# A change to a kernel

A Trainium2 kernel in raw Bass. Each change is traced through the code before it is run; then its result is given, and at the end why.

## The inputs

From the reference program:

~~~python
D_MODEL = 1024
BATCH = 1
SEQ = 128
DEPTH = 2
DEC_BATCH = 1
DEC_SEQ = 512
PAST_LEN = 128
GRID_W = 64
EPS = 1e-6
F_MIN = 1e-20
CHUNK = 64
H_A = 8
DK_A = 128
DV_A = D_MODEL // H_A
F_A = H_A * DK_A
DVT_A = H_A * DV_A
HGRN_IN = F_A + DVT_A + F_A + F_A + DVT_A
H_B = 4
DK_B = D_MODEL // 2 // H_B
DV_B = D_MODEL // H_B
KT_B = H_B * DK_B
DVT_B = H_B * DV_B
QKV_B = 2 * KT_B + DVT_B
GLA_RANK = 16
GATE_NORM = 16.0
CONV_K = 3
GLA_IN = QKV_B + DVT_B + 2 * GLA_RANK
P_HEADS = 8
N_KEYS = 128
N_EXPERTS = N_KEYS * N_KEYS
P_TOPK = 16
P_QDIM = 256
P_HALF = P_QDIM // 2
PEER_CHUNK = 128
N_A = (DEPTH + 1) // 2
N_B = DEPTH // 2
kernel_name = "hybrid_hgrn2_gla_peer_diffusion_step"
f32 = jnp.float32
_drawn_inputs = setup_inputs
def setup_inputs(seed: int = 0) -> dict:
    key = jax.random.key(seed)
    ks = jax.random.split(key, 26)
    nrm = lambda k, shape, s: jax.random.normal(k, shape, jnp.float32) * s
    return {
        "x_prompt": nrm(ks[0], (BATCH, SEQ, D_MODEL), 1.0),
        "x_sample": nrm(ks[1], (DEC_BATCH, DEC_SEQ, D_MODEL), 1.0),
        "state_hgrn": nrm(ks[2], (DEC_BATCH, N_A, 2, H_A, DK_A, DV_A), 0.5),
        "state_gla": nrm(ks[3], (DEC_BATCH, N_B, 2, H_B, DK_B, DV_B), 1.0),
        "c": nrm(ks[4], (DEC_BATCH, D_MODEL), 1.0),
        "c_ctx": nrm(ks[5], (D_MODEL,), 1.0),
        "ada_w": nrm(ks[6], (DEPTH, D_MODEL, 6 * D_MODEL), 0.5 * D_MODEL ** -0.5),
        "ada_b": nrm(ks[7], (DEPTH, 6 * D_MODEL), 0.02),
        "norm1_w": 1.0 + nrm(ks[8], (DEPTH, D_MODEL), 0.02),
        "norm2_w": 1.0 + nrm(ks[9], (DEPTH, D_MODEL), 0.02),
        "final_norm_w": 1.0 + nrm(ks[10], (D_MODEL,), 0.02),
        "hgrn_w_in": nrm(ks[11], (N_A, D_MODEL, HGRN_IN), D_MODEL ** -0.5),
        "hgrn_lb": nrm(ks[12], (N_A, 2, F_A), 0.5),
        "hgrn_gnorm_w": 1.0 + nrm(ks[13], (N_A, DV_A), 0.02),
        "hgrn_w_out": nrm(ks[14], (N_A, DVT_A, D_MODEL), DVT_A ** -0.5),
        "gla_w_in": nrm(ks[15], (N_B, D_MODEL, GLA_IN), D_MODEL ** -0.5),
        "gla_conv_w": nrm(ks[16], (N_B, CONV_K, CONV_K, QKV_B), 1.0 / CONV_K),
        "gla_w_gate": nrm(ks[17], (N_B, 2, GLA_RANK, KT_B), GLA_RANK ** -0.5),
        "gla_b_gate": nrm(ks[18], (N_B, 2, KT_B), 0.1),
        "gla_gnorm_w": 1.0 + nrm(ks[19], (N_B, DV_B), 0.02),
        "gla_w_out": nrm(ks[20], (N_B, DVT_B, D_MODEL), DVT_B ** -0.5),
        "peer_w_q": nrm(ks[21], (DEPTH, D_MODEL, P_HEADS * P_QDIM), D_MODEL ** -0.5),
        "peer_keys": nrm(ks[22], (DEPTH, P_HEADS, 2, N_KEYS, P_HALF), P_HALF ** -0.5),
        "peer_u": nrm(ks[23], (DEPTH, N_EXPERTS, D_MODEL), D_MODEL ** -0.5),
        "peer_v": nrm(ks[24], (DEPTH, N_EXPERTS, D_MODEL), 0.5),
    }
def setup_inputs(seed=0):
    import zlib
    import numpy as np
    out = dict(_drawn_inputs(seed))
    spreads = {}
    factors = {'state_hgrn': 8.0,
     'state_gla': 5.08,
     'norm2_w': 3.202,
     'final_norm_w': 2.923,
     'hgrn_gnorm_w': 5.205,
     'gla_gnorm_w': 8.0}
    for name, (base, spread) in spreads.items():
        noise = np.random.default_rng([zlib.crc32(name.encode()), seed]).standard_normal(out[name].shape)
        drawn = base * np.exp(spread * noise) if base else spread * noise
        out[name] = __import__('jax').numpy.asarray(drawn.astype(out[name].dtype))
    for name, factor in factors.items():
        out[name] = (out[name] * factor).astype(out[name].dtype)
    return out
~~~

## The kernel

This version passes the check below. Parts that the changes do not touch are left out, as marked.

~~~python
import numpy as np
from contextlib import ExitStack
import concourse.bass as bass
from concourse import mybir
F32 = mybir.dt.float32
F32R = mybir.dt.float32r
BF16 = mybir.dt.bfloat16
U32 = mybir.dt.uint32
U16 = mybir.dt.uint16
I32 = mybir.dt.int32
ALU = mybir.AluOpType
ACT = mybir.ActivationFunctionType
AX = mybir.AxisListType
P = 128
D = 1024
DC = D // P
TS, TC = 512, 128
T = TS + TC
NT = T // P
# ... lines 20 to 22 left out
EPS = 1e-6
# ... lines 24 to 35 left out
RING = 8
VEC = {}
# ... lines 38 to 47 left out
def alone(eng, passed):
    eng.sem_inc(passed, 1)
def halves():
    return [(0, slice(0, HALF)), (1, slice(HALF, T))]
def parts():
    return [(0, slice(0, TS)), (1, slice(TS, T))]
class Mixer:
    def __init__(self, kind):
        self.gla = kind == "gla"
        self.heads = 4 if self.gla else 8
        self.dv = D // self.heads
# ... lines 59 to 127 left out
def setup(nc, a, c, x_sp, x_saved):
# ... lines 129 to 132 left out
    with ExitStack() as s:
# ... lines 134 to 151 left out
        sq = [sb(f"sq{i}", [P, T]) for i in range(2)]
# ... lines 153 to 157 left out
        ada_mm, row_out, row_turned, mod_done, iot, sig, rows_z, squared, gathered = (sem(n) for n in
# ... lines 159 to 180 left out
        def _(pool):
# ... lines 182 to 199 left out
            for k in range(1, DC):
                pool.wait_ge(squared, k + 1)
# ... lines 202 to 222 left out
        def _(dve):
# ... lines 224 to 263 left out
            NCB = NB // P
            def add_bias(n):
                l, at = n // NBL, n % NBL * NCB
                bias = c["vec"][:, VEC["ada_b"] + 48 * l + at:VEC["ada_b"] + 48 * l + at + NCB]
                dve.wait_ge(row_turned, n + 1)
                nc.vector.tensor_tensor(c["mod"][:, l, at:at + NCB, :], pc[n % 2][:, :, :],
                                        bias.unsqueeze(2).to_broadcast([P, NCB, 2]), ALU.add).then_inc(mod_done, 1)
# ... lines 271 to 283 left out
        def _(act):
# ... lines 285 to 297 left out
            def square(k):
                if k >= 3:
                    act.wait_ge(gathered, k - 2)
                act.activation(sq[k % 2][:, :] if k else c["acc"][:, :], xT[:, k, :], ACT.Square).then_inc(squared, 1)
# ... lines 302 to 319 left out
                    last = nc.tensor.transpose(pt[g % 2][:, 0, :], rows[:, g, :], c["ident"][:, :])
# ... lines 321 to 352 left out
class Norm:
# ... lines 354 to 356 left out
        self.spread = [spread_s[:, t, :] for t in range(NT - 1)] + [spread_c]
        self.by = [spread_s.rearrange("p t n -> p (t n)"), spread_c]
        self.w0 = VEC["norm2" if which else "norm1"] + 8 * layer
        self.sh, self.sc = 24 * which, 24 * which + 8
        self.inv = c["inv"][:, 0:NT]
        self.summed, self.inverted, self.rooted, self.spread_done, self.y_done, self.hi_done, self.lo_done = (
            sem(n) for n in ("n_summed", "n_inverted", "n_rooted", "n_spread_done", "n_y_done", "n_hi_done",
                             "n_lo_done"))
    def tensor(self, pe):
# ... lines 366 to 369 left out
        last.then_inc(self.summed, 1)
        pe.wait_ge(self.rooted, 1)
        for t in range(NT):
            last = nc.tensor.matmul(self.spread[t], self.inv[:, t:t + 1].to_broadcast([P, P]), c["ident"][:, :],
                                    start=True, stop=True)
        last.then_inc(self.spread_done, 1)
    def root(self, act):
        act.wait_ge(self.inverted, 1)
        act.activation(self.inv, self.inv, ACT.Sqrt).then_inc(self.rooted, 1)
    def high(self, act, k):
        act.wait_ge(self.y_done, k + 1)
        for v, cols in parts():
            last = act.activation(self.h_hi[:, k, cols], self.y[k % 3][:, cols], ACT.Identity,
                                  bias=self.c["mod"][:, self.layer, self.sh + k, v:v + 1])
        last.then_inc(self.hi_done, 1)
    def vector(self, dve):
        nc, c = self.nc, self.c
        dve.wait_ge(self.summed, 1)
# ... lines 388 to 390 left out
        dve.drain().then_inc(self.inverted, 1)
# ... lines 392 to 418 left out
        for i, cols in halves():
# ... lines 420 to 430 left out
def mixer(nc, a, c, mx, h_hi, h_lo, weights, out, layer, x_saved):
    oT = c["x"]
    NV, DV, NCH, TURNS, H = mx.nv, mx.dv, mx.nch, mx.turns, mx.heads
    w_in = a["gla_w_in" if mx.gla else "hgrn_w_in"][0].rearrange("(k p) n -> p k n", p=P)
    s0 = a["state_gla" if mx.gla else "state_hgrn"][0, 0]
    s_new = out[3 if mx.gla else 2][0, 0]
    w_out = a["gla_w_out" if mx.gla else "hgrn_w_out"][0].rearrange("(k p) n -> p k n", p=P)
    gw = VEC["gla_g" if mx.gla else "hgrn_g"]
    w_raw, w_hi, w_lo = weights
    L, E = len(mx.late), len(mx.early)
    KEY_TURNS = [(g, [(g + n, d, t) for n, (d, t) in enumerate(tiles)]) for g, tiles in (
        (0, [(0, 0), (0, 1), (0, 2), (0, 3)]), (4, [(0, 4), (1, 0), (1, 1), (1, 2)]), (8, [(1, 3), (1, 4)]))]
    VALUES = NT * NV
    VALUE_TURNS = [list(range(n, min(n + 4, VALUES))) for n in range(0, VALUES, 4)]
    NG = len(KEY_TURNS) + len(VALUE_TURNS)
    KVR = 4 // NV
    WITH_STATE = [(0, 0), (0, 1), (0, 2), (0, 4), (1, 3), (1, 2), (1, 1), (1, 4)]
    tag = "gla" if mx.gla else "hgrn"
    UNIT_G = 1.0 / 16.0 if mx.gla else 1.0
    STEPS = [1, 2, 4, 8, 16, 32, 64]
    FINE_AT = [5 * P + n * NF * FINE for n in range(2)] + [8 * P + n * NF * FINE for n in range(3)]
    with ExitStack() as s:
        sb = lambda n, sh, dt=F32: s.enter_context(nc.sbuf_tensor(f"{n}_{tag}", sh, dt))
        sem = stage_semaphores(nc, s, f"_{tag}")
        ps = lambda n, sh: s.enter_context(nc.psum_tensor(f"{n}_{tag}", sh, F32))
        zc = sb("zc", [P, 2, T])
        k2 = sb("k2", [P, 2, T]) if mx.gla else None
# ... lines 458 to 461 left out
        v = sb("v", [P, NV, T])
        og = sb("og", [P, NV, T])
# ... lines 464 to 467 left out
        S = sb("S", [P, 2, NT, DV])
        pp = [ps(f"pp{i}", [P, 512]) for i in range(2)]
        pS = ps("pS", [P, 12 * P])
        pT = ps("pT", [P, 4, P])
        pX = ps("pX", [P, 4, P])
        pO = ps("pO", [P, 4, P])
# ... lines 474 to 484 stand in the diff
        kept = [sem(f"kept{d}") for d in range(2)]
        w_loaded = [sem(f"w_loaded{i}") for i in range(2)]
        if mx.gla:
            wg = sb("wg", [P, 2, P])
            lowT = sb("lowT", [P, T])
            wg_in, wg_zero, conv_done, v_ready, sig_done, kd_done, ln_done, logs_done = (sem(n) for n in (
                "wg_in", "wg_zero", "conv_done", "v_ready", "sig_done", "kd_done", "ln_done", "logs_done"))
        block = s.enter_context(nc.Block())
# ... lines 493 to 499 stand in the diff
        per_buf = [len([j for j in range(NCH) if j % 2 == b]) for b in range(2)]
        early_buf = [len([j for j in range(L, NCH) if j % 2 == b]) for b in range(2)]
        ODD = NCH % 2
# ... lines 503 to 505 left out
        def column(h, j):
            _, col0, step = mx.chunks[j]
            return h * step + (col0 + (step if j >= L else 0))
# ... lines 509 to 514 left out
        def w_out_made(b):
            return (H - 1) * NCH + (PRE + E + L + b + 1)
        def w_out_loaded(b):
            return loaded_value(H - 1, L - 2 + b) + 16
        def turn_of(j):
            return j
        def halves_done(h, turn, i):
            return h * (2 * TURNS) + (2 * (PRE + TURNS - L + turn) + i + 1)
        def before(h, j):
            if j >= 2 and not (isinstance(h, int) and h == -1 and j - 2 < L):
                return 0, j - 2
            if isinstance(h, int) and h == -1:
# ... lines 527 to 564 left out
        def out_slot(t):
            if t < 3:
                return (pO, pX, pT)[t][:, 0:NV, :]
            first = (0, 8 * P)[t - 3]
            return pS[:, first:first + NV * P].rearrange("p (v t) -> p v t", t=P)
        def tap_ap(h, y, x, tap0):
            n = 3 * y + x
            first = (VEC["conv"] + 16 * n if n < 8 else VEC["conv8"]) + tap0[0]
            return c["vec"][:, bass.ds(h * tap0[1] + first, 1)]
        @block.sync
        def _(sp):
# ... lines 576 to 585 left out
            def head(h, final):
                sp.wait_ge(o_done, h * NT + 1)
                alone(sp, sp_passed)
                sp.wait_ge(s_out, h * 32 + 32)
                sp.dma_start(S[:, 0, 0, :], s0[0][bass.ds(h, 1)].rearrange("o p v -> p (o v)")).then_inc(s_in, 16)
                sp.dma_start(S[:, 1, 3, :], s0[1][bass.ds(h, 1)].rearrange("o p v -> p (o v)")).then_inc(s_in, 16)
# ... lines 592 to 598 left out
                if final:
                    for b in range(2):
                        sp.wait_ge(*lo_done(h, L - 2 + b))
# ... lines 602 to 606 left out
                for d in range(2):
                    sp.dma_start(s_new[d][bass.ds(h, 1)].rearrange("o p v -> p (o v)"), S[:, d, 4, :]) \
                        .then_inc(s_out, 16)
            sp.sem_inc(s_out, 32)
# ... lines 611 to 621 left out
            sp.wait_ge(s_out, 32 * H + 32)
        @block.gpsimd
        def _(pool):
            def lo(h, j):
                pool.wait_ge(w_hi_done, chunks_done(h, j))
                b = j % 2
                pool.tensor_tensor(w_lo[b][:, :, :], w_raw[b][:, :, :], w_hi[b][:, :, :].bitcast(F32),
                                   ALU.subtract).then_inc(lo_done(h, j)[0], 1)
            def head(h, final):
                for n in range(NV):
                    pool.wait_ge(gate_in, h * NV + (n + 1))
                    pool.tensor_tensor(og[:, n, :], og[:, n, :], sig_og, ALU.mult).then_inc(gate_done, 1)
# ... lines 634 to 658 left out
        def _(act):
# ... lines 660 to 672 left out
            def copy(dst, turn, h, func=ACT.Copy, bias=None, which=BOTH):
                for i in which:
                    cols = halves()[i][1]
# ... lines 676 to 679 left out
                    act.activation(dst[:, cols], pp[i][:, 0:HALF], func, **kw).then_inc(copied, 1)
            def value_chunk(h, n, which=BOTH):
                for i in which:
                    cols = halves()[i][1]
# ... lines 684 to 686 left out
                    act.activation(zc[:, n, cols], pp[i][:, 0:HALF], ACT.Copy).then_inc(copied, 1)
# ... lines 688 to 701 left out
            def decays(h):
# ... lines 703 to 713 left out
                act.activation(zc[:, 1, :], zc[:, 0, :], ACT.Sigmoid).then_inc(q_sig_done, 1)
# ... lines 715 to 720 left out
                for d in range(2):
                    act.activation(run[:, 1 + 2 * d, :], run[:, 1 + 2 * d, :], ACT.Identity,
                                   scale=c["oml"][:, bass.ds(h + 8 * d, 1)])
                act.drain().then_inc(qk_ready, 1)
            def decay_exp(h):
                act.wait_ge(logs_done, h + 1)
                act.activation(f2[:, :, :], g2[:, :, :], ACT.Exp, scale=UNIT_G).then_inc(f_ready, 1)
# ... lines 728 to 732 left out
            def turned_copies(h, g0, groups):
                for i, (first, n) in enumerate(groups):
                    g = g0 + i
                    act.wait_ge(turned, h * NG + (g + 1))
                    act.activation(tt[:, first:first + n, :], turned_bank(g)[:, 0:n, :], ACT.Copy).then_inc(turned_out, 1)
            def turned_keys(h):
                turned_copies(h, 0, [(first, len(tiles)) for first, tiles in KEY_TURNS])
            def turned_values(h):
                turned_copies(h, len(KEY_TURNS), [(10 + tiles[0], len(tiles)) for tiles in VALUE_TURNS])
            def output_gates(h, n, final, which=BOTH):
                if 0 in which:
                    if n:
                        act.wait_ge(gate_done, h * NV + n)
                    elif not (isinstance(h, int) and h == 0):
                        act.wait_ge(gated, h)
                for i in which:
                    cols = halves()[i][1]
                    act.wait_ge(proj, halves_done(h, NV + n, i))
                    act.activation(sig_og[:, cols], pp[i][:, 0:HALF], ACT.Sigmoid)
                    last = act.activation(og[:, n, cols], pp[i][:, 0:HALF], ACT.Copy)
                    last.then_inc(copied, 1)
                if 1 in which:
                    act.drain().then_inc(gate_in, 1)
                    next_hi(h, NV + n, final)
            def squares(h):
                act.drain()
                for n in range(NV):
# ... lines 760 to 768 stand in the diff
                if mx.gla:
                    convolved = [k2[:, 0, :], k2[:, 1, :], v[:, 0, :], v[:, 1, :]]
                    def sig(j):
# ... lines 772 to 779 left out
                    act.activation(kd, run[:, 1, :], ACT.Copy, scale=2.0).then_inc(kd_done, 1)
# ... lines 781 to 783 left out
                    value_chunk(h, 1, (0,))
                    keep(h, 2, 4)
                    value_chunk(h, 1, (1,))
                    next_hi(h, 1, final)
# ... lines 788 to 798 stand in the diff
                    if not final:
                        early(h, 0)
                    turned_values(h)
                    if not final:
# ... lines 803 to 806 left out
                else:
# ... lines 808 to 815 left out
                        early(h, 0, (0,))
                    if not first_of(h):
                        roots(h - 1)
                    keep(h, 5, 7)
# ... lines 820 to 827 stand in the diff
                        early(h, 2)
                        decays(h + 1)
                for t in range(NT):
                    act.wait_ge(o_done, h * NT + (1 + t + 1))
                    act.activation(oT[:, bass.ds(h * NV, NV), t * P:(t + 1) * P], out_slot(t), ACT.Copy) \
                        .then_inc(o_out, 1)
                    if t == 2 and mx.gla and not final:
                        decay_exp(h + 1)
                squares(h)
                if final:
                    for b in range(2):
                        act.wait_ge(w_loaded[b], w_out_loaded(b))
                        act.wait_ge(proj, halves_done(h, L - 2 + b, 1))
                        act.activation(w_hi[b][:, :, :], w_raw[b][:, :, :], ACT.Copy).then_inc(w_hi_done, 1)
                    roots(h)
            act.sem_inc(o_out, 1)
            nm.root(act)
            if mx.gla:
                act.wait_ge(w_loaded[0], 16)
                act.activation(w_hi[0][:, :, :], w_raw[0][:, :, :], ACT.Copy).then_inc(w_hi_done, 1)
            else:
                hi(-1, L)
            for k in range(DC):
                nm.high(act, k)
                if k == 2 and not mx.gla:
                    hi(-1, L + 1)
            act.wait_ge(x_saved, 16 * layer + 16)
            if mx.gla:
                for i, cols in halves():
                    act.wait_ge(proj, i + 1)
                    act.activation(lowT[:, cols], pp[i][:, 0:HALF], ACT.Copy).then_inc(copied, 1)
                hi(-1, L)
                hi(-1, L + 1)
# ... lines 861 to 863 left out
            if mx.gla:
# ... lines 865 to 870 left out
        def _(dve):
# ... lines 872 to 876 left out
            def conv(h, j0, half):
# ... lines 878 to 883 left out
                for y, x in taps[4 * half:4 * half + 4]:
                    r0, r1 = max(0, 1 - y), min(ROWS, ROWS + 1 - y)
                    w0, w1 = max(0, 1 - x), min(GRID_W, GRID_W + 1 - x)
                    for j in pair:
# ... lines 888 to 890 left out
                        if y == 1:
                            u0, u1 = TS + max(0, 1 - x), TS + min(TC, TC + 1 - x)
                            nc.vector.scalar_tensor_tensor(dst[:, u0:u1], zsl[:, u0 + x - 1:u1 + x - 1],
                                                           tap_ap(h, y, x, where[j]), dst[:, u0:u1], ALU.mult, ALU.add)
                        nc.vector.scalar_tensor_tensor(
                            gd[:, r0:r1, w0:w1], gz[:, r0 + y - 1:r1 + y - 1, w0 + x - 1:w1 + x - 1],
                            tap_ap(h, y, x, where[j]), gd[:, r0:r1, w0:w1], ALU.mult, ALU.add)
# ... lines 898 to 905 left out
            def lo(h, j, final):
                if j < L or not final:
                    b = j % 2
                    dve.wait_ge(w_hi_done, chunks_done(h, j))
                    nc.vector.tensor_sub(w_lo[b][:, :, :], w_raw[b][:, :, :], w_hi[b][:, :, :].bitcast(F32)) \
                        .then_inc(lo_dve, 1)
            def head(h, final):
                def silu(j):
                    dve.wait_ge(sig_done, h * 4 + (j + 1))
                    return nc.vector.scalar_tensor_tensor(dests[j], convolved[j], scales[j], g2[:, j % 2, :],
                                                          ALU.mult, ALU.mult)
# ... lines 917 to 919 left out
                def gate(h):
                    dve.wait_ge(squared, h * NV + NV)
                    dve.wait_ge(gate_done, h * NV + NV)
                    alone(dve, dve_passed)
                    for n in range(NV):
                        o = oT[:, bass.ds(h * NV + n, 1), :].rearrange("p o t -> p (o t)")
                        last = nc.vector.scalar_tensor_tensor(o, o, c["vec"][:, gw + n:gw + n + 1], og[:, n, :],
# ... lines 927 to 939 stand in the diff
                        pairs = tots[s][:, :, :].rearrange("p d (n h) -> p d n h", h=2)
                        nc.vector.tensor_mul(tots[s + 1][:, :, :], pairs[:, :, :, 0], pairs[:, :, :, 1])
                        for d in range(2):
                            dve.wait_ge(kept[d], h * len(STEPS) + (s + 1))
# ... lines 944 to 946 left out
                dve.wait_ge(o_done, h * NT + 1)
                if mx.gla:
# ... lines 949 to 952 left out
                    decayed_queries()
                    double(0, 2)
                    lo(h, 2, final)
                    if not first:
# ... lines 957 to 969 stand in the diff
                    dve.drain().then_inc(v_ready, 1)
                else:
                    dve.wait_ge(q_sig_done, h + 1)
                    nc.vector.tensor_mul(q, zc[:, 0, :], zc[:, 1, :])
# ... lines 974 to 979 left out
                    double(0, 1)
                    lo(h, 2, final)
                    if not first:
# ... lines 983 to 992 stand in the diff
                    fine = pS[:, FINE_AT[t0]:FINE_AT[t1 - 1] + NF * FINE].rearrange("p (t l j) -> p t l j", l=NF, j=FINE)
                    nc.vector.tensor_mul(fm[:, t0:t1], fine, c["fine_mask"][:, :, :].unsqueeze(1)
                                         .to_broadcast([P, t1 - t0, NF, FINE]))
                dve.drain()
                nc.vector.tensor_reduce(near[:, :, :], fm.rearrange("p t l j -> p t j l"), AX.X, ALU.add)
                dve.drain()
                nc.vector.tensor_copy(am[:, :, :].rearrange("p t (b j) -> p t b j", j=FINE),
                                      near[:, :, :].unsqueeze(2).to_broadcast([P, NT, P // FINE, FINE]))
                dve.drain()
                nc.vector.copy_predicated(am[:, :, :].rearrange("p t j -> p (t j)"),
                                          c["coarse_mask"][:, :, :].rearrange("p t j -> p (t j)").bitcast(U16),
                                          pS[:, 0:NT * P]).then_inc(masked, 1)
                dve.wait_ge(s_in, h * 32 + 32)
                for i, (d, t) in enumerate(WITH_STATE):
                    dve.wait_ge(kv, h * 8 + (i // KVR + 1) * KVR)
                    r = (i % KVR) * NV
                    update = (pX, pO)[i // KVR % 2][:, r:r + NV, :].rearrange("p a b -> p (a b)")
                    if t == NT - 1:
                        nc.vector.tensor_copy(S[:, d, t, :], update)
                    else:
                        nxt = t + 1 if d == 0 else t - 1
                        nc.vector.scalar_tensor_tensor(S[:, d, nxt, :], S[:, d, t, :], ebl[:, d, t:t + 1],
                                                       update, ALU.mult, ALU.add)
# ... lines 1016 to 1021 stand in the diff
                    dve.wait_ge(w_hi_done, chunks_done(h + 1, 0))
                    nc.vector.tensor_sub(w_lo[0][:, :, :], w_raw[0][:, :, :], w_hi[0][:, :, :].bitcast(F32)) \
                        .then_inc(lo_first, 1)
                if mx.gla and not final:
                    dve.wait_ge(copied, halves_done(h, L + 1, 1))
# ... lines 1027 to 1030 left out
            if mx.gla:
                dve.wait_ge(copied, halves_done(-1, L + 1, 1))
# ... lines 1033 to 1040 left out
        def _(pe):
            pe.sem_inc(o_done, 1)
            def free(h, turn, i):
                if not (isinstance(h, int) and h == -1 and PRE == 0 and turn == L):
                    pe.wait_ge(copied, halves_done(h, turn - 1, i))
            def project(h, j):
                pe.wait_ge(*lo_done(h, j))
                for i, cols in halves():
                    free(h, j, i)
                    split_product(nc, pp[i][:, 0:HALF], w_hi[j % 2], w_lo[j % 2], h_hi, h_lo, cols).then_inc(proj, 1)
            def project_early(h, j0):
                for j in range(j0, NCH):
                    project(h, j)
                if mx.gla:
                    pe.wait_ge(wg_in, h * 32 + 64)
                    for d in range(2):
                        for i, cols in halves():
                            free(h, NCH + d, i)
                            nc.tensor.matmul(pp[i][:, 0:HALF], wg[96:128, d, :], lowT[96:128, cols],
# ... lines 1060 to 1081 stand in the diff
                    for r, src in enumerate(tiles):
                        last = nc.tensor.transpose(turned_bank(g)[:, r, :], src, c["ident"][:, :])
                    last.then_inc(turned, 1)
                def turn_values():
                    if mx.gla:
                        pe.wait_ge(v_ready, h + 1)
                    for i, tiles in enumerate(VALUE_TURNS):
                        turn(len(KEY_TURNS) + i, [v[:, n % NV, n // NV * P:(n // NV + 1) * P] for n in tiles])
                def level_scores(t, l):
                    if l < 3:
                        blocks = ([(64 * b, 64 - 64 * b, 64) for b in range(2)], [(64 * b, 64 * b, 64) for b in range(2)],
                                  [(32 * b, 32 * b, 32) for b in range(4)])[l]
                        for r, col, n in blocks:
                            nc.tensor.matmul(pS[r:r + n, t * P + col:t * P + col + n], ex[:, 1, l, t * P + r:t * P + r + n],
# ... lines 1096 to 1098 left out
                def near_scores(t, slot, keys, queries):
                    at = FINE_AT[t] + slot * FINE
                    for r in range(0, P, FINE):
                        tok = slice(t * P + r, t * P + r + FINE)
                        last = nc.tensor.matmul(pS[r:r + FINE, at:at + FINE], keys[:, tok], queries[:, tok],
                                                start=True, stop=True)
                    return last
                pe.wait_ge(o_out, h * NT + 1)
                for d in range(2):
                    pe.wait_ge(run_at[d], h * (len(STEPS) + 1) + (len(STEPS) + 1))
                for g, (first, tiles) in enumerate(KEY_TURNS):
                    turn(g, [run[:, 1 + 2 * d, t * P:(t + 1) * P] for _, d, t in tiles])
                if not mx.gla:
                    turn_values()
# ... lines 1113 to 1119 stand in the diff
                    for t in range(NT):
                        level_scores(t, l)
                for l in range(3, NL):
                    for t in range(NT):
                        level_scores(t, l)
                for t in range(NT):
                    last = near_scores(t, NF - 1, kd, q)
                last.then_inc(att, 1)
                if mx.gla:
                    turn_values()
                pe.wait_ge(turned_out, h * NG + NG)
                for i, (d, t) in enumerate(WITH_STATE):
                    if i >= 2 * KVR and i % KVR == 0:
                        pe.wait_ge(s_done, h * 8 + (i - KVR))
                    r = (i % KVR) * NV
                    nc.tensor.matmul((pX, pO)[i // KVR % 2][:, r:r + NV, :], tt[:, d * NT + t, :],
                                     tt[:, 10 + t * NV:10 + t * NV + NV, :], start=True, stop=True).then_inc(kv, 1)
                if not final:
                    project_early(h, L + 1 if mx.gla else L + 2)
                pe.wait_ge(masked, h + 2)
                pe.wait_ge(s_done, h * 8 + 8)
                for t in range(NT):
                    tok = slice(t * P, (t + 1) * P)
                    for vv in range(NV):
                        terms = [(tt[:, 10 + t * NV + vv, :], am[:, t, :])]
                        if t < NT - 1:
                            terms += [(S[:, d, t, vv * P:(vv + 1) * P], run[:, 2 * d, tok]) for d in range(2)]
                        for n, (lhsT, rhs) in enumerate(terms):
                            last = nc.tensor.matmul(out_slot(t)[:, vv, :], lhsT, rhs, start=(n == 0),
                                                    stop=(n == len(terms) - 1))
                    last.then_inc(o_done, 1)
# ... lines 1151 to 1156 stand in the diff
            if mx.gla:
                project(-1, L)
            project_early(-1, L + 1)
            head(0, False)
# ... lines 1161 to 1163 left out
def mix_out(nc, a, c, mx, h_hi, h_lo, weights, x_sp, layer):
    AHEAD = 2
    w_out = a["gla_w_out" if mx.gla else "hgrn_w_out"][0].rearrange("(k p) n -> p k n", p=P)
    w_raw, w_hi, w_lo = weights
    oT = c["x"]
    with ExitStack() as s:
        sb = lambda n, sh, dt=F32: s.enter_context(nc.sbuf_tensor(f"{n}_mo{layer}", sh, dt))
        sem = stage_semaphores(nc, s, f"_mo{layer}")
        ps = lambda n, sh: s.enter_context(nc.psum_tensor(f"{n}_mo{layer}", sh, F32))
        x = sb("x", [P, DC, T])
        sq = sb("sq", [P, DC, T])
        pp = [[ps(f"pp{j}_{i}", [P, 512]) for i in range(2)] for j in range(AHEAD)]
        hi_done, lo_done, w_hi_done, w_lo_done, proj, added, x_ready, squared, x_in = (sem(n) for n in (
            "hi_done", "lo_done", "w_hi_done", "w_lo_done", "proj", "added", "x_ready", "squared", "x_in"))
# ... lines 1178 to 1195 left out
        def _(act):
# ... lines 1197 to 1200 left out
            def square(k):
                act.wait_ge(x_ready, k + 1)
                act.activation(sq[:, k, :] if k else c["acc"][:, :], c["x"][:, k, :], ACT.Square).then_inc(squared, 1)
# ... lines 1204 to 1234 left out
        def _(dve):
# ... lines 1236 to 1239 left out
            def gather(k):
                dve.wait_ge(squared, k + 1)
# ... lines 1242 to 1258 left out
def retrieve(nc, a, c, h_hi, h_lo, chosen, layer):
# ... lines 1260 to 1263 left out
    with ExitStack() as s:
        sb = lambda n, sh, dt=F32: s.enter_context(nc.sbuf_tensor(f"{n}_re{layer}", sh, dt))
        sem = stage_semaphores(nc, s, f"_re{layer}")
        ps = lambda n, sh: s.enter_context(nc.psum_tensor(f"{n}_re{layer}", sh, F32))
# ... lines 1268 to 1282 left out
        pS = [ps(f"pS{i}", [P, 8, P]) for i in range(2)]
# ... lines 1284 to 1288 left out
        dve_passed = sem("dve_passed")
# ... lines 1290 to 1304 left out
        nm = Norm(nc, c, h_hi, h_lo, layer, 1, sem, y, pS[0][:, 0, 0:NT], pS[1][:, 0:4, :], pS[1][:, 4, :])
# ... lines 1306 to 1343 left out
        def _(act):
# ... lines 1345 to 1350 left out
            def copies(h, b):
# ... lines 1352 to 1354 left out
                for i, cols in halves():
                    act.wait_ge(proj, h * 4 + (4 + 2 * b + i + 1))
                    act.activation(qT[b][:, cols], pq[i][:, 0:HALF], ACT.Copy).then_inc(q_out, 1)
# ... lines 1358 to 1396 left out
        def _(pe):
# ... lines 1398 to 1400 left out
            def project(h, b, turns=True):
                pe.wait_ge(k_loaded[b], h * 16 + 16)
                pe.wait_ge(k_out, h * 2 + (1 + b))
                nc.tensor.transpose(pk[:, :], kraw[b][:, :], c["ident"][:, :]).then_inc(k_turned, 1)
                pe.wait_ge(w_lo_done, h * 2 + (2 + b + 1))
                for i, cols in halves():
                    if i == 1 and turns:
                        turn_row(h - 1, b)
                    pe.wait_ge(q_out, h * 4 + (1 + 2 * b + i))
                    split_product(nc, pq[i][:, 0:HALF], w_hi[b], w_lo[b], h_hi, h_lo, cols).then_inc(proj, 1)
# ... lines 1411 to 1420 left out
            nc.tensor.transpose(pk[:, :], kraw[0][:, :], c["ident"][:, :]).then_inc(k_turned, 1)
# ... lines 1422 to 1454 left out
        def _(dve):
# ... lines 1456 to 1470 left out
            with dve.Fori(0, PH) as h:
# ... lines 1472 to 1476 left out
                for rows, n, at in ((slice(0, 4), 16, 0), (slice(4, 8), 4, 64), (slice(8, 16), 1, 80)):
                    r = rows.stop - rows.start
                    first = top[:, 0, :, rows].unsqueeze(3).to_broadcast([P, NT, r, n])
# ... lines 1480 to 1490 left out
            if later:
                dve.wait_ge(mod_done, 2 * PH)
                bias = c["vec"][:, VEC["ada_b"] + 48 * (layer + 1):VEC["ada_b"] + 48 * (layer + 2)]
# ... lines 1494 to 1496 left out
def route(nc, c, chosen, gates_dram, ctx_index, ctx_gate, layer):
    UNIT = 8
    RING = 4
# ... lines 1500 to 1504 left out
    with ExitStack() as s:
        sb = lambda n, sh, dt=F32: s.enter_context(nc.sbuf_tensor(f"{n}_ro{layer}", sh, dt))
        sem = stage_semaphores(nc, s, f"_ro{layer}")
        ps = lambda n, sh: s.enter_context(nc.psum_tensor(f"{n}_ro{layer}", sh, F32))
# ... lines 1509 to 1526 left out
        first = [sb(f"first{i}", [P, UNIT, P]) for i in range(RING)]
# ... lines 1528 to 1532 left out
        iot, iota_up, sub_done, exp_done, ranked, gated, tr, tr_out, spread, taken, collected, found_out, keyed = (
            sem(n) for n in ("iot", "iota_up", "sub_done", "exp_done", "ranked", "gated", "tr", "tr_out", "spread",
# ... lines 1535 to 1546 left out
        def _(pool):
# ... lines 1548 to 1550 left out
            with pool.Fori(0, PER // RING) as i:
                for b in range(RING):
                    pool.wait_ge(first_hot, i * RING + (b + 1))
                    gate = gateT[:, bass.ds(i * (RING * UNIT) + b * UNIT, UNIT)]
                    pool.tensor_tensor(first[b][:, :, :], first[b][:, :, :],
                                       gate.unsqueeze(2).to_broadcast([P, UNIT, P]), ALU.mult).then_inc(weighed, 1)
        @block.vector
        def _(dve):
# ... lines 1559 to 1584 left out
            dve.drain().then_inc(gated, 1)
            def look_up(g):
                t0, t1 = groups[g]
                for n in range(LOOK):
# ... lines 1589 to 1591 left out
                    dve.wait_ge(spread, g * LOOK + n + 1)
                    if n >= 4:
                        dve.wait_ge(collected, g * LOOK + n - 3)
                    nc.vector.scalar_tensor_tensor(picked[n % 4][:, 0:t1 - t0], rankT[:, l, t0:t1], float(r),
                                                   bb[n % 2][:, 0:t1 - t0], ALU.is_equal, ALU.mult).then_inc(taken, 1)
# ... lines 1597 to 1600 left out
            with dve.Fori(0, PER // RING) as i:
                for b in range(RING):
                    dve.wait_ge(mm, i * RING + (b + 1))
                    hots(first[b], 0, i, b).then_inc(first_hot, 1)
# ... lines 1605 to 1620 left out
        def _(pe):
            pe.sem_inc(mm, RING)
            def turn(dst, src):
                return nc.tensor.transpose(dst, src, c["ident"][:, :])
# ... lines 1625 to 1642 left out
            pe.wait_ge(gated, 1)
# ... lines 1644 to 1647 left out
            def look_up(g):
                t0, t1 = groups[g]
                w = slice(0, t1 - t0)
                def spread_key(n):
                    if n >= 2:
                        pe.wait_ge(taken, g * LOOK + n - 1)
                    nc.tensor.matmul(bb[n % 2][:, w], sel[:, n % TOPK, :], keyT[:, n // TOPK, t0:t1],
                                     start=True, stop=True).then_inc(spread, 1)
# ... lines 1656 to 1688 left out
        def _(act):
# ... lines 1690 to 1726 left out
            for n in range(TD // STORE):
# ... lines 1728 to 1730 left out
                with act.Fori(0, PER_STORE // RING) as i:
# ... lines 1732 to 1734 left out
                    for b in range(RING):
# ... lines 1736 to 1738 left out
                        if b == 0:
                            distances(i, n, 1)
                            act.drain()
                            act.activation(second[OWN][:, :, :], second[OWN][:, :, :], ACT.Relu, scale=-1.0,
                                           bias=c["one"][:, 0:1]).then_inc(second_act, 1)
# ... lines 1744 to 1753 left out
def experts(nc, a, c, h_hi, h_lo, x_sp, gates_dram, ctx_index, ctx_gate, layer, x_saved):
# ... lines 1755 to 1761 left out
    with ExitStack() as s:
        sb = lambda n, sh, dt=F32: s.enter_context(nc.sbuf_tensor(f"{n}_ex{layer}", sh, dt))
        sem = stage_semaphores(nc, s, f"_ex{layer}")
        ps = lambda n, sh: s.enter_context(nc.psum_tensor(f"{n}_ex{layer}", sh, F32))
# ... lines 1766 to 1784 left out
        py = [ps(f"py{i}", [P, HALF_D]) for i in range(NB)]
# ... lines 1786 to 1789 left out
        squared, gathered, x_added, h_turned, h_read, row_free, rows_dotted, rows_gelu, rows_done, y_act, y_dve, y_turned = (
            sem(n) for n in ("squared", "gathered", "x_added", "h_turned", "h_read", "row_free", "rows_dotted",
# ... lines 1792 to 1823 left out
        def _(pool):
# ... lines 1825 to 1835 left out
            for k in range(1, DC):
                pool.wait_ge(squared, k + 1)
                if k >= 2:
                    pool.wait_ge(gathered, k - 1)
                pool.tensor_tensor(c["acc"][:, :], c["acc"][:, :], rows[k % 2][:, 0:T], ALU.add).then_inc(gathered, 1)
        @block.scalar
        def _(act):
# ... lines 1843 to 1874 left out
            for k in range(DC):
# ... lines 1876 to 1878 left out
                act.activation(rows[k % 2][:, 0:T] if k else c["acc"][:, :], xT[:, k, :], ACT.Square).then_inc(squared, 1)
        @block.vector
        def _(dve):
# ... lines 1882 to 1892 left out
            def gathered(i, j, of_v):
# ... lines 1894 to 1897 left out
                if of_v:
                    nc.vector.scalar_tensor_tensor(row_acc[g][:, :], rows[j][:, :], factor[:, j:j + 1],
                                                   row_acc[g][:, :], ALU.mult, ALU.add).then_inc(row_free, 1)
                else:
                    nc.vector.tensor_tensor_reduce(rows[j][:, :], rows[j][:, :], h_row[g][:, :], 1.0, 0.0,
                                                   ALU.mult, ALU.add, accum_out=dots[:, j:j + 1]).then_inc(row_free, 1)
# ... lines 1904 to 2012 left out
                last_ = nc.tensor.transpose(pT[:, k, :], u_raw[0][:, k * P:(k + 1) * P], c["ident"][:, :])
# ... lines 2014 to 2033 left out
                    last_ = nc.tensor.transpose(dst, src[:, k * P:(k + 1) * P], c["ident"][:, :])
                last_.then_inc(y_turned, 1)
def finish(nc, c, out):
    with ExitStack() as s:
        sb = lambda n, sh, dt=F32: s.enter_context(nc.sbuf_tensor(f"{n}_fi", sh, dt))
        sem = stage_semaphores(nc, s, f"_fi")
        ps = lambda n, sh: s.enter_context(nc.psum_tensor(f"{n}_fi", sh, F32))
        x, inv = c["x"], c["inv"][:, 0:NT]
# ... lines 2042 to 2044 left out
        weighed, summed, inverted, rooted, tr, out_a, out_d, stored = (sem(n) for n in
# ... lines 2046 to 2056 left out
        def _(pe):
# ... lines 2058 to 2060 left out
            last.then_inc(summed, 1)
# ... lines 2062 to 2070 left out
        def _(act):
            act.wait_ge(inverted, 1)
            act.activation(inv, inv, ACT.Sqrt)
            act.drain().then_inc(rooted, 1)
            for t in range(NT):
                act.wait_ge(tr, 2 * t + 1)
                act.activation(y[:, t, 0:512], pt[2 * t % 4][:, :, :].rearrange("p a b -> p (a b)"), ACT.Copy,
                               scale=inv[:, t:t + 1]).then_inc(out_a, 1)
        @block.vector
        def _(dve):
            def weigh(k):
                w = VEC["final"] + k
                nc.vector.tensor_scalar(x[:, k, :], x[:, k, :], c["vec"][:, w:w + 1], None, ALU.mult).then_inc(weighed, 1)
            weigh(0)
            weigh(1)
            dve.wait_ge(summed, 1)
# ... lines 2087 to 2089 left out
            dve.drain().then_inc(inverted, 1)
            for k in range(2, DC):
                weigh(k)
            dve.wait_ge(rooted, 1)
            for t in range(NT):
                dve.wait_ge(tr, 2 * t + 2)
                nc.vector.tensor_scalar(y[:, t, 512:1024], pt[(2 * t + 1) % 4][:, :, :].rearrange("p a b -> p (a b)"),
                                        inv[:, t:t + 1], None, ALU.mult).then_inc(out_d, 1)
# ... lines 2098 to 2114 left out
~~~

## The check

Each version is built for the chip and then run in the instruction-level simulator with its race detector on. The run must end, and the outputs must be finite and agree with the reference within bounds. A version can fail by a data race, a semaphore race, a deadlock, NaN or inf, wrong values, a read of memory that it has not written, or a refusal by the build. The simulator fills memory that was never written with NaN and refuses most reads of bytes that still belong to an earlier tile.

## Change 1, to the kernel above

~~~diff
--- before.py
+++ after.py
@@ -474,11 +474,11 @@
         q, kd, f2, ebl = own[:, 0, :], own[:, 1, :], tots[0], tots[len(STEPS)]
         fm = own[:, :, :].rearrange("p a t -> p (a t)")[:, 0:NT * NF * FINE].rearrange("p (t l j) -> p t l j", l=NF, j=FINE)
         (w_hi_done, lo_first, lo_dve, proj, copied, f_ready, qk_ready, turned, turned_out, kv, s_done, att, masked,
-         o_done, o_out, s_in, s_out, gate_in, gate_done, gated, squared, summed, rooted, normed, q_sig_done, sp_passed,
+         o_done, o_out, s_in, s_out, gate_in, gate_done, gated, squared, summed, inverted, rooted, o_spread, normed, q_sig_done, sp_passed,
          act_passed) = (
             sem(n) for n in ("w_hi_done", "lo_first", "lo_dve", "proj", "copied", "f_ready", "qk_ready", "turned",
                              "turned_out", "kv", "s_done", "att", "masked", "o_done", "o_out", "s_in", "s_out",
-                             "gate_in", "gate_done", "gated", "squared", "summed", "rooted", "normed", "q_sig_done", "sp_passed",
+                             "gate_in", "gate_done", "gated", "squared", "summed", "inverted", "rooted", "o_spread", "normed", "q_sig_done", "sp_passed",
                              "act_passed"))
         dve_passed = sem("dve_passed")
         run_at = [sem(f"run_at{d}") for d in range(2)]
@@ -493,7 +493,9 @@
         sig_og = am[:, :, :].rearrange("p t j -> p (t j)")
         scratch = tt[:, :, :].rearrange("p n j -> p (n j)")
         sq = [scratch[:, n * T:(n + 1) * T] for n in range(NV)]
-        root = scratch[:, NV * T:(NV + 1) * T]
+        root = c["inv"][:, 0:NT]
+        spread_at = [pO[:, t, :] for t in range(NT - 1)] + [pS[:, 8 * P:9 * P]]
+        spread_by = [pO[:, :, :].rearrange("p t j -> p (t j)"), pS[:, 8 * P:9 * P]]
         nm = Norm(nc, c, h_hi, h_lo, layer, 0, sem, [ex[:, 0, i, :] for i in range(3)], pO[:, 1, 0:NT], pX[:, :, :],
                   pO[:, 0, :])
         PRE = 1 if mx.gla else 0
@@ -760,9 +762,8 @@
                     act.activation(sq[n], oT[:, bass.ds(h * NV + n, 1), :].rearrange("p o t -> p (o t)"), ACT.Square) \
                         .then_inc(squared, 1)
             def roots(h):
-                act.wait_ge(summed, h + 1)
-                act.activation(root, pS[:, 0:T], ACT.Sqrt, scale=float(D / mx.dv), bias=c["eps"][:, 0:1]) \
-                    .then_inc(rooted, 1)
+                act.wait_ge(inverted, h + 1)
+                act.activation(root, root, ACT.Sqrt).then_inc(rooted, 1)
             def first_of(h):
                 return isinstance(h, int) and h == 0
             def head(h, final):
@@ -788,11 +789,10 @@
                     keep(h, 4, 6)
                     output_gates(h, 0, final, (0,))
                     keep(h, 6, 7)
+                    if not first_of(h):
+                        roots(h - 1)
                     output_gates(h, 0, final, (1,))
                     output_gates(h, 1, final)
-                    if not first_of(h):
-                        roots(h - 1)
-                        act.wait_ge(normed, h)
                     turned_keys(h)
                     sig(2)
                     sig(3)
@@ -820,8 +820,6 @@
                     if not final:
                         early(h, 0, (1,))
                         early(h, 1)
-                    if not first_of(h):
-                        act.wait_ge(normed, h)
                     turned_keys(h)
                     turned_values(h)
                     if not final:
@@ -927,13 +925,18 @@
                                                               ALU.mult, ALU.mult)
                     last.then_inc(gated, 1)
                 def norm(h):
-                    dve.wait_ge(rooted, h + 1)
-                    nc.vector.reciprocal(root, root)
-                    dve.drain()
+                    dve.wait_ge(o_spread, h + 1)
+                    alone(dve, dve_passed)
                     for n in range(NV):
                         o = oT[:, bass.ds(h * NV + n, 1), :].rearrange("p o t -> p (o t)")
-                        last = nc.vector.tensor_mul(o, o, root)
+                        for (_, cols), by in zip(parts(), spread_by):
+                            last = nc.vector.tensor_mul(o[:, cols], o[:, cols], by)
                     last.then_inc(normed, 1)
+                def mean_squares(h):
+                    dve.wait_ge(summed, h + 1)
+                    nc.vector.tensor_scalar(root, pS[:, 0:NT], float(D / mx.dv), EPS, ALU.mult, ALU.add)
+                    dve.drain()
+                    nc.vector.reciprocal(root, root).then_inc(inverted, 1)
                 first = isinstance(h, int) and h == 0
                 def double(s0, s1):
                     for s in range(s0, s1):
@@ -957,13 +960,15 @@
                         gate(h - 1)
                     double(2, 4)
                     lo(h, 3, final)
+                    if not first:
+                        mean_squares(h - 1)
                     double(4, 7)
+                    if not first:
+                        norm(h - 1)
                     lo(h, 4, final)
                     dve.wait_ge(copied, halves_done(h, 1, 1))
                     conv(h, 2, 0)
                     lo(h, 5, final)
-                    if not first:
-                        norm(h - 1)
                     conv(h, 2, 1)
                     silu(2)
                     silu(3)
@@ -983,10 +988,12 @@
                         gate(h - 1)
                     double(1, 3)
                     lo(h, 3, final)
+                    if not first:
+                        mean_squares(h - 1)
                     double(3, 7)
-                    lo(h, 4, final)
                     if not first:
                         norm(h - 1)
+                    lo(h, 4, final)
                 dve.wait_ge(gate_done, h * NV + NV)
                 dve.wait_ge(att, h + 1)
                 for t0, t1 in ((0, 2), (2, NT)):
@@ -1016,6 +1023,7 @@
                     dve.drain().then_inc(s_done, 1)
                 if final:
                     gate(h)
+                    mean_squares(h)
                     norm(h)
                     dve.drain()
                 if ODD and not final:
@@ -1060,22 +1068,32 @@
                                              start=True, stop=True).then_inc(proj, 1)
             def sums(h):
                 pe.wait_ge(squared, h * NV + NV)
-                for c0, c1 in ((0, 512), (512, T)):
+                for t in range(NT):
                     for n in range(NV):
-                        last = nc.tensor.matmul(pS[:, c0:c1], c["ones_d"][:, :], sq[n][:, c0:c1], start=(n == 0),
-                                                stop=(n == NV - 1))
+                        last = nc.tensor.matmul(pS[:, t:t + 1], sq[n][:, t * P:(t + 1) * P], c["ones_d"][:, 0:1],
+                                                start=(n == 0), stop=(n == NV - 1))
                 last.then_inc(summed, 1)
+            def spread(h):
+                pe.wait_ge(rooted, h + 1)
+                for t in range(NT):
+                    last = nc.tensor.matmul(spread_at[t], root[:, t:t + 1].to_broadcast([P, P]), c["ident"][:, :],
+                                            start=True, stop=True)
+                last.then_inc(o_spread, 1)
             def head(h, final):
                 first = isinstance(h, int) and h == 0
                 for j in range(L):
                     project(h, j)
-                    if j == 1 and not first:
+                    if j == 0 and not first:
                         pe.wait_ge(o_out, h * NT + 1)
                         sums(h - 1)
+                    if j == 2 and not first:
+                        spread(h - 1)
                 if not final:
                     project(h, L)
-                    if not mx.gla:
-                        project(h, L + 1)
+                if not mx.gla and not first:
+                    spread(h - 1)
+                if not final and not mx.gla:
+                    project(h, L + 1)
                 def turn(g, tiles):
                     if g >= 2:
                         pe.wait_ge(turned_out, h * NG + (g - 1))
@@ -1113,7 +1131,7 @@
                 for d in range(2):
                     pe.wait_ge(kept[d], h * len(STEPS) + len(STEPS))
                 if not first:
-                    pe.wait_ge(rooted, h)
+                    pe.wait_ge(normed, h)
                 if mx.gla:
                     pe.wait_ge(kd_done, h + 1)
                 for l in range(3):
@@ -1151,6 +1169,7 @@
                 if final:
                     pe.wait_ge(o_out, h * NT + NT + 1)
                     sums(h)
+                    spread(h)
             nm.tensor(pe)
             pe.wait_ge(lo_dve, 1)
             first_product(nc, pe, nm, pp, w_hi[L % 2 if PRE == 0 else 0], w_lo[L % 2 if PRE == 0 else 0], proj)
~~~

### Trace

**Step 1. Hunks in order.**
1. New semaphores `inverted` and `o_spread`, in both the tuple and the name list at the same positions.
2. `root` moves from `scratch` (in `tt`) to `c["inv"][:, 0:NT]`. `spread_at` and `spread_by` name the whole `pO` bank and `pS[:, 8*P:9*P]`.
3. `roots` waits `inverted` and takes Sqrt of `root` in place.
4. gla act: `roots(h - 1)` moves before the second half of gate 0, and the wait on `normed` goes.
5. hgrn act: the wait on `normed` before `turned_keys` goes.
6. DVE: `norm` multiplies from PSUM after `o_spread`; new `mean_squares`.
7. gla DVE: `mean_squares` before `double(4, 7)`, `norm` after it.
8. hgrn DVE: `mean_squares` before `double(3, 7)`, `norm` before `lo(h, 4)`.
9. Final DVE: `mean_squares(h)` added.
10. PE: `sums` writes `pS[:, t:t+1]`; new `spread`; `sums` moves to j == 0, and `spread` sits after j == 2 or after `project(h, L)`.
11. PE waits `normed` instead of `rooted` before the scores.
12. Final PE: `spread(h)`.

**Step 2. Is the arithmetic the same?** Per t, `sums` uses `sq[n][:, t*P:(t+1)*P]` as stationary [128,128] and `ones_d[:, 0:1]` as moving [128,1]. The result is [128 tokens, 1], summed over n. Earlier, every row of `ones_d.T @ sq` held the same kind of column sum, and the scale `D / mx.dv` is unchanged. `mean_squares` gives ms + EPS, then the reciprocal, then Sqrt: the rsqrt. In `spread`, the stationary `root[:, t:t+1].to_broadcast([P, P])` times the identity gives out[m, n] = root[n], token n's factor on every partition, which is the form `Norm.tensor` prints. `parts()` is 0:512 and 512:640; `spread_by` is [P,512] and [P,128]. The shapes match `o[:, cols]`.

**Step 3. Do accumulation flags hurt?** The PSUM page of the Trainium skill says a first matmul clears the written bits of its whole bank, not the data. Five groups share bank 0 of `pS`, columns 0 to 4. Each runs n = 0..NV-1 to its end before the next opens, and a finished column is only read. `spread`'s matmuls are single, with start and stop. Nothing accumulates across a clear.

**Step 4. Operand rules.** `tensor_mul(o, o, by)` has one PSUM input, and `tensor_scalar` has one PSUM input and SBUF output; both are legal for VectorE. A spread output is 128 fp32, within one bank. `pS[:, 8*P:...]` starts at byte 4096 of a three-bank tensor, so it lies in its third bank. Space does not grow.

**Step 5. `sq` and `tt`.** Could `turned_keys(h)` overwrite squares that PE still reads, now that the wait on `normed` is gone? For gla, `roots(h - 1)` precedes `turned_keys(h)` on act, and it waits `inverted >= h`. That increment follows DVE's wait on `summed >= h`, which PE's last sum posts. The chain orders the reads before the copies. In hgrn `roots(h - 1)` stands before `keep(h, 5, 7)`, likewise earlier. The old `root` bytes in `tt` are no longer used by this path.

**Step 6. `c["inv"]`.** Who holds it when `mean_squares(0)` writes in head 1? The opening `Norm` used it, and its products feed head 0 before this. From one head to the next: `spread(h-1)` reads `root`, posts `o_spread`, and DVE waits for that in `norm(h-1)` before any `mean_squares(h)`. For the in-place pair, `dve.drain()` stands between `tensor_scalar` and `reciprocal`; act waits `inverted`, PE waits `rooted`.

**Step 7. `oT` read after write.** `gate(h-1)` writes `oT`, and `norm(h-1)` reads it on the same engine. `alone` is only a semaphore increment and does not serve as a drain. The drain inside `mean_squares(h-1)` falls between the two, in the loop and in the final head. VectorE must also not begin before act's squares have read `oT`: `gate` waits `squared`.

**Step 8. PSUM banks.** Before `sums(h-1)`, PE waits `o_out >= h*NT+1`. With the initial credit that means all 5 copies of each of h heads, so `out_slot` 0 (`pO`), 3 and 4 (`pS`) are free. After `summed`, PE writes only `pp` until `rooted`, so `mean_squares` reads bank 0 alone. `spread` writes `pO` and the third bank of `pS`; act's last reads there are covered by the same wait. While `norm` reads them, PE goes on to `project` (`pp`) and key turns. Scores into `pS` come after `pe.wait_ge(normed, h)`. Products into `pO` for `kv` come later still. In hgrn `turn_values()` also precedes the wait. The open point is `turned_bank`, whose definition is left out: if it named `pO`, the turns would collide with `norm`. The `g >= 2` wait shows two banks in rotation, and the printed lines do not show `pO` among them.

**Step 9. Deadlock, gla, h = 1.** Late turns are values 0, 1 and gates 2, 3 (`NV + n`). PE: project 0, then sums (needs only head 0's copies and squares), project 1, project 2, spread. DVE: `double(2, 4)`, `lo(1, 3)`, `mean_squares(0)`, `double(4, 7)`, `norm(0)`. Act: `keep(2, 4)`, value 1, `next_hi(1, 1)`, `keep(4, 6)`, gate 0 first half, `keep(6, 7)`, `roots(0)`.
- `mean_squares` needs `summed` >= 1, which PE posts after project 0.
- `keep(4, 6)` needs DVE's doubling, behind `mean_squares`: no back edge.
- Gate 0 first half needs project 2's first half; PE reaches it before `spread`, since both halves need turn 1 copied and `lo(1, 2)`.
- `double`'s last step needs `kept` 14, from `keep(6, 7)`, before `roots`.
- `spread` needs `rooted` 1; `norm` then needs `o_spread` 1.

`lo(1, 4)`, behind `norm`, needs gate 0's second half, which act does after `roots`. Project 3 needs `lo(1, 3)`, already issued. No cycle forms.

**Step 10. Deadlock, hgrn.** Late L = 2, so j == 2 never occurs and the separate `spread(h - 1)` runs once, after `project(h, 2)`. Act's `early(h, 0, (0,))` before `roots` needs that projection's first half, already issued. `mean_squares` precedes `double(3, 7)`; `roots` precedes `keep(5, 7)`, which DVE's doubling serves without needing `norm`. `double` ends on that keep, then `norm` takes `o_spread`. `project(h, 3)` follows spread and needs `lo(h, 3)`, which precedes `mean_squares`. For gla the separate spread is skipped by `not mx.gla`, so there is no doubled increment.

**Step 11. Counts and the final head.** `summed`, `inverted`, `rooted`, `o_spread` and `normed` gain one per head, and each waits for h + 1 (or h for the prior head). In the last head PE does `spread(H-2)` in order (hgrn: with no `project(h, L)` before it), then at the end `sums(H-1)`, `spread(H-1)`. Act runs `roots(h)` after its `w_hi` work, whose waits are on old projections and loads. DVE runs gate, mean squares, norm. Each has its producer ahead of it. One engine increments each semaphore.

**Step 12. Weighing.** No fault is found in the printed lines. The riskiest new access is `norm` reading `pO` and `pS` while PE moves on; for the score writes it is closed by `pe.wait_ge(normed, h)`, and for key turns it rests on the unseen `turned_bank`. The forecast is a pass, with a bank race as the main residual risk.

Verdict before the run: it passes the check (chance of passing: 80 in 100).

### Result

The version failed with a data race.

~~~text
PsumBankConflict: PSUM bank conflict (core 0): PE WRITE(pS_hgrn) and the earlier DVE READ(pS_hgrn) both use PSUM bank 4, partitions 0-31, and nothing orders them: the earlier instruction is DVE instruction #173 and engine PE is only synchronized with DVE instructions through #171.
Prior Instruction I-1694 : DVE TensorTensor out=[dt.float32@x_set:R[DVE_tmp_1699][[5120, 128], [1, 128]]] in=[dt.float32@x_set:R[DVE_tmp_1699][[5120, 128], [1, 128]], dt.float32@pS_hgrn_set+1024:[[1536, 128], [1, 128]]] op=AluOpType.mult  update:S[normed_hgrn]++1
Current Instruction I-2824 :  PE Matmult out=[dt.float32@pS_hgrn_set+1024:[[1536, 32], [1, 32]]] in=[dt.float32@ex_hgrn_set+2176:[[8960, 128], [1, 32]], dt.float32@ex_hgrn_set+6656:[[8960, 128], [1, 32]]] start_tensor_calc=True stop_tensor_calc=True tile_size=(128, 32) tile_position=(0, 0) 
~~~

## Trying a fix

The message names `norm`'s second multiply, DVE #173, which reads `pS` at column 1024, `pS[:, 8 * P:9 * P]`. The write is a near score: `FINE_AT[2]` is 8 * P, and 2176 = 3 * 640 + 256 gives level 3, t = 2. PE is ordered only through #171, likely `double`'s last step, which it awaits by `run_at`. Two multiplies follow that step. So the printed `pe.wait_ge(normed, h)` did not carry #173; likely its count was already met by an increment in a left-out line, though no printed line shows one. The change's `spread_at` and `spread_by` put this PSUM read behind that count. A repair needs a completion count that belongs to these reads alone. A drain after both multiplies, posting a fresh semaphore, covers `pO` and `pS` together and in both kinds of mixer.

~~~diff
--- before.py
+++ after.py
@@ -482,4 +482,5 @@
                              "act_passed"))
         dve_passed = sem("dve_passed")
+        spread_read = sem("spread_read")
         run_at = [sem(f"run_at{d}") for d in range(2)]
         kept = [sem(f"kept{d}") for d in range(2)]
@@ -933,4 +934,5 @@
                             last = nc.vector.tensor_mul(o[:, cols], o[:, cols], by)
                     last.then_inc(normed, 1)
+                    dve.drain().then_inc(spread_read, 1)
                 def mean_squares(h):
                     dve.wait_ge(summed, h + 1)
@@ -1132,5 +1134,5 @@
                     pe.wait_ge(kept[d], h * len(STEPS) + len(STEPS))
                 if not first:
-                    pe.wait_ge(normed, h)
+                    pe.wait_ge(spread_read, h)
                 if mx.gla:
                     pe.wait_ge(kd_done, h + 1)
~~~

`spread_read` reaches h only after the drain behind `norm(h - 1)`, so every score of head h follows both multiplies. Its producer stands where `normed` stood, so no new cycle forms, and no other line can fill the count. One more semaphore is taken per mixer stage. The main risks are a left-out line that writes `pO` or `pS` before this wait, such as `turned_bank`, and that the reason for the missing order is only inferred. Chance of passing: 60 in 100.

The patched version failed with a data race.

~~~text
PsumBankConflict: PSUM bank conflict (core 0): PE WRITE(pS_hgrn) and the earlier DVE READ(pS_hgrn) both use PSUM bank 4, partitions 0-31, and nothing orders them: the earlier instruction is DVE instruction #173 and engine PE is only synchronized with DVE instructions through #171. Two engines may not access one 2048-byte PSUM bank within the same 32-partition quadrant at the same time, reads included and whether or not their bytes overlap (here partitions 0-127 on DVE and 0-31 on PE): the bank is one single-ported RAM per partition and the hardware does not arbitrate. On trn2 the NEFF runs to completion and NRT reports TRAINIUM_NC_ERROR_TYPE_PSUM_COLLISION (NRT_EXEC_COMPLETED_WITH_ERR, code 1004), a colliding read can return corrupted data and a colliding Activation or DVE write is mostly dropped; measured for every pairing of a PE write, an Activation read or write and a DVE read or write in one block, clean across quadrants and across banks. Order the two with a semaphore wait, or put them on different banks. (neuron-cc's scheduler fences such pairs, in a pass concourse does not ru
~~~

### A second try, on top of the first

The run shows the first try's cause was wrong: a fresh semaphore left the same message, #173 against #171, so no stray increment is at fault. The wait itself is never emitted. PE's `head` sets `first` to a bool, but `for g, (first, tiles) in enumerate(KEY_TURNS):` rebinds it to 0, 4 and 8. After that loop `not first` is false in every head, so the wait under the bare `if not first:` is dropped. Before the change the wait there, on `rooted`, was dropped too; in hgrn the change made it the only guard between `norm`'s reads of `pS` and the scores. The earlier uses of `first` stand before the loop and hold. A repair can keep the flag: rename the loop's unused variable. The added semaphore and drain are then needless and go; `normed` suffices.

~~~diff
--- before.py
+++ after.py
@@ -482,5 +482,4 @@
                              "act_passed"))
         dve_passed = sem("dve_passed")
-        spread_read = sem("spread_read")
         run_at = [sem(f"run_at{d}") for d in range(2)]
         kept = [sem(f"kept{d}") for d in range(2)]
@@ -934,5 +933,4 @@
                             last = nc.vector.tensor_mul(o[:, cols], o[:, cols], by)
                     last.then_inc(normed, 1)
-                    dve.drain().then_inc(spread_read, 1)
                 def mean_squares(h):
                     dve.wait_ge(summed, h + 1)
@@ -1127,5 +1125,5 @@
                 for d in range(2):
                     pe.wait_ge(run_at[d], h * (len(STEPS) + 1) + (len(STEPS) + 1))
-                for g, (first, tiles) in enumerate(KEY_TURNS):
+                for g, (_, tiles) in enumerate(KEY_TURNS):
                     turn(g, [run[:, 1 + 2 * d, t * P:(t + 1) * P] for _, d, t in tiles])
                 if not mx.gla:
@@ -1134,5 +1132,5 @@
                     pe.wait_ge(kept[d], h * len(STEPS) + len(STEPS))
                 if not first:
-                    pe.wait_ge(spread_read, h)
+                    pe.wait_ge(normed, h)
                 if mx.gla:
                     pe.wait_ge(kd_done, h + 1)
~~~

With `first` still a bool, PE waits for `normed` >= h in every head after head 0, so scores and later `kv` products follow both multiplies. `norm(h - 1)` needs only `o_spread`, which PE posts before its turns, and steps whose `kept` waits PE already awaits, so no cycle forms; head 0 still skips the wait. What remains is `turned_bank`, which is left out: key turns still precede the wait and would collide if it named `pO`. Chance of passing: 88 in 100.

The patched version passed the check.

The pass bears out that the dead flag was the fault: the rename alone makes the wait real, and it cures it for `pS` and the later `kv` writes to `pO`. The patched version was not run on a chip. The wait also holds levels 0 to 2, whose columns 0 to 639 lie outside the banks that `norm` reads, so that overlap is given up. The first try guessed at left-out lines, and its "every score of head h follows both multiplies" was false: that wait was never emitted. The gla side was in the same run and not tested alone.

## Why change 1 failed

The deciding rule is from the Trainium skill's page on PSUM: two engines on one bank and quadrant must be ordered. Before the change `norm` read `root` from `tt`, act's `roots(h - 1)` stood before `turned_keys`, and act's wait on `normed` stood there too; kept, it would have ordered the new reads through `turned_out`. On a chip an overlap raises `PSUM_COLLISION` and mostly corrupts the read, depending on timing (not run).

The trace in hindsight. Step 8 went wrong: "Scores into `pS` come after `pe.wait_ge(normed, h)`." It took the guard `if not first:` at its name and did not follow `first` through the loop over `KEY_TURNS` in the same function. Its sentence on the products into `pO` leaned on the same dead wait: in hgrn no printed wait orders those writes after `norm` either, while in gla `turn_values` first waits `v_ready`, which DVE posts after `norm`.

Step 1 (item 11) and step 11 counted a wait that the program lacks. Step 12 ranked the right access as riskiest but closed it with that line, and put the residual risk on `turned_bank`; the patched version passes with the key turns still ahead of the wait. Step 5 asked what the removed `normed` wait protected only for `tt`, not for the PSUM banks that it would have covered through `turned_out`.

Steps 9 and 10 hold: the early tests of `first` run before the rebinding.

To carry over. When a change drops one engine's wait and relies on another under a Python flag, trace that flag from its assignment to the guard, loop targets included, to see that the wait is emitted at all. For the removed wait, list every bank it ordered through later semaphores.
